# A change to a kernel

A Trainium2 kernel in raw Bass. Each change is traced through the code before it is run; then its result is given, and at the end why.

## The inputs

From the reference program:

~~~python
D_MODEL = 1024
BATCH = 1
SEQ = 512
DEPTH = 2
DEC_BATCH = 1
DEC_SEQ = 32
PAST_LEN = 128
CHUNK = 64
N_EVEN = (DEPTH + 1) // 2
N_ODD = DEPTH // 2
EPS = 1e-6
NEG_INF = -1e30
A_WIDTH = D_MODEL // 2
A_CONV = 3
B_HEADS = 8
B_KV_HEADS = 2
B_HEAD_DIM = 64
IDX_HEADS = 8
IDX_DIM = 32
TOPK_MAX = 256
Q_BLOCK = 128
REL_BUCKETS = 32
REL_MAX_DIST = 128
RNN_WIDTH = D_MODEL
RNN_BLOCKS = 8
RNN_BLOCK = RNN_WIDTH // RNN_BLOCKS
C_CONV = 4
RG_C = 8.0
MEM_LEN = 256
X_HEADS = 4
X_HEAD_DIM = D_MODEL // X_HEADS
D_FF = 2816
F_CONV = 3
EVEN_SIZES = (A_WIDTH, A_WIDTH, A_WIDTH, B_HEADS * B_HEAD_DIM, B_KV_HEADS * B_HEAD_DIM,
              B_KV_HEADS * B_HEAD_DIM, IDX_HEADS * IDX_DIM, IDX_DIM, IDX_HEADS)
EVEN_IN = 3 * A_WIDTH + B_HEADS * B_HEAD_DIM + 2 * B_KV_HEADS * B_HEAD_DIM + IDX_HEADS * IDX_DIM + IDX_DIM + IDX_HEADS
EVEN_OUT = A_WIDTH + B_HEADS * B_HEAD_DIM
kernel_name = "hybrid_streaming_conv_dsa_rglru_step"
~~~

The reference program's inputs, by name, type and shape:

~~~text
x_prompt: float32 [1, 512, 1024]
x_sample: float32 [1, 32, 1024]
cache_b_k: float32 [1, 1, 128, 2, 64]
cache_b_v: float32 [1, 1, 128, 2, 64]
cache_b_kidx: float32 [1, 1, 128, 32]
state_a_conv: float32 [1, 1, 2, 512]
state_c_conv: float32 [1, 1, 3, 1024]
state_c_h: float32 [1, 1, 1024]
state_ffn_conv: float32 [2, 1, 2, 2816]
cache_mem_k: float32 [2, 1, 256, 4, 256]
cache_mem_v: float32 [2, 1, 256, 4, 256]
mem_prompt: float32 [1, 256, 1024]
rel_table: float32 [32, 8]
g_mix: float32 [2, 1024]
w_in_even: float32 [1, 1024, 2600]
a_conv_w: float32 [1, 3, 512]
b_q_norm: float32 [1, 64]
b_k_norm: float32 [1, 64]
w_out_even: float32 [1, 1024, 1024]
w_in_odd: float32 [1, 1024, 2048]
c_conv_w: float32 [1, 4, 1024]
c_conv_b: float32 [1, 1024]
c_w_a: float32 [1, 8, 128, 128]
c_b_a: float32 [1, 1024]
c_w_i: float32 [1, 8, 128, 128]
c_b_i: float32 [1, 1024]
c_lambda: float32 [1, 1024]
w_out_odd: float32 [1, 1024, 1024]
g_mem: float32 [2, 1024]
g_x: float32 [2, 1024]
w_xq: float32 [2, 1024, 1024]
w_xk: float32 [2, 1024, 1024]
w_xv: float32 [2, 1024, 1024]
x_q_norm: float32 [2, 256]
x_k_norm: float32 [2, 256]
w_xo: float32 [2, 1024, 1024]
g_ffn: float32 [2, 1024]
w_up: float32 [2, 1024, 5632]
f_conv_w: float32 [2, 3, 2816]
f_conv_b: float32 [2, 2816]
w_down: float32 [2, 2816, 1024]
~~~

## The kernel

This version passes the check below. Parts that the changes do not touch are left out, as marked.

~~~python
import math
from contextlib import ExitStack
import numpy as np
import concourse.bass as bass
from concourse import mybir
P = 128
PROMPT, GAP, SAMPLE = 512, 4, 32
SS = PROMPT + GAP
T = SS + SAMPLE
H = T // 2
D, KT = 1024, 8
PAST = 128
DEPTH = 2
HEADS, HD, IDX_HEADS, IDX_DIM = 8, 64, 8, 32
XHEADS, MEM = 4, 256
FF_T, HALF_T = 22, 11
KEYS = PROMPT + PAST + SAMPLE
EPS = 1e-6
NEG = -1e30
TAKEN = -3e38
CHUNK_MAX = HALF_T * P
F32 = mybir.dt.float32
F32R = mybir.dt.float32r
BF16 = mybir.dt.bfloat16
ALU = mybir.AluOpType
ACT = mybir.ActivationFunctionType
AXX = mybir.AxisListType.X
PAR_FIELDS = [("g_mix", 16), ("g_x", 16), ("g_ffn", 16), ("g_mem", 16), ("xq", 4), ("xk", 4), ("bq", 1),
              ("bk", 1), ("a_w", 12), ("c_w", 32), ("c_b", 8), ("ba", 8), ("bi", 8), ("lam", 8),
              ("f_w", 132), ("f_b", 44), ("a_hist", 16), ("c_hist", 32), ("f_hist", 176), ("h0", 8), ("eps", 1)]
PAR = {}
# ... lines 32 to 35 left out
PAR_COLS = _at
A_TILES = 4
EVEN_HEAD = 9
PHASES = [("in_even", EVEN_HEAD + 5 * A_TILES, 1024), ("mv0", 8, 1024), ("out_even", 8, 1024),
# ... lines 40 to 44 left out
C0, T0, COLS = {}, {}, []
_c = _t = 0
for _name, _n, _cols in PHASES:
    C0[_name], T0[_name] = _c, _t
# ... lines 49 to 51 left out
N_CHUNKS, N_EVICTS = _c, _t
MK_AT = [[("in_even", EVEN_HEAD + 5 * (_m // 2) + 1 + 2 * (_m % 2)) for _m in range(8)], [("gate", 2 * _m) for _m in range(8)]]
MKC = [[C0[_p] + _i for _p, _i in _row] for _row in MK_AT]
MKT = [[T0[_p] + _i for _p, _i in _row] for _row in MK_AT]
DVE_LO = range(C0["mv0"] + 2, C0["mv0"] + 8)
QTILES = [(128 * j, 128, 0, 128 * (j + 1), 0 if j == 0 else 16) for j in range(4)] + [(SS, SAMPLE, PROMPT, PAST + SAMPLE, 5)]
TOPK_TILES = [1, 2, 3, 4]
SC_OFF = {1: 0, 2: 256, 3: 640, 4: 1152}
MB_OFF = {0: 0, 1: 128, 2: 384, 3: 768, 4: 1280}
BIAS_OFF = {0: 384, 1: 256, 2: 128, 3: 0, 4: 256}
IDX_STEPS = [(j, h) for j in TOPK_TILES for h in range(IDX_HEADS)]
TOPK_ROUNDS = [(j, r) for j in TOPK_TILES for r in range(QTILES[j][4])]
UNITS = [(j, n, t) for j in range(5) for n in range(2) for t in range(4)]
STD_USES = [("n", 0), ("m", 0)] + [("h", u) for u in range(9)] + [("n", 1)] + [("h", u) for u in range(9, 13)] + [
    ("n", 2), ("n", 3)] + [("h", u) for u in range(13, 17)] + [("n", 4)] + [("h", u) for u in range(17, 21)] + [("n", 5)]
HN0 = {"in_even": 0, "mk0": 5, "xq0": 9, "mk1": 13, "xq1": 17}
READS = {"in_even": 0, "xq0": 1, "up0a": 2, "in_odd": 3, "xq1": 4, "up1a": 5}
FEEDS = {"out_even": 1, "xo0": 2, "down0b": 3, "out_odd": 4, "xo1": 5}
XUNITS = [0, 1, 2, 4, 3]
HN_BEFORE = [0, 9, 13, 13, 17, 21]
GAIN = [("g_mix", 0), ("g_x", 0), ("g_ffn", 0), ("g_mix", 8), ("g_x", 8), ("g_ffn", 8)]
class Steps:
    def __init__(self):
        self.base, self.local = 0, 0
    def next(self):
        self.local += 1
        return self.base + self.local
    def enter(self, i, per_turn):
        self.saved, self.per_turn = self.base + self.local, per_turn
        self.base, self.local = self.saved + i * per_turn, 0
    def leave(self, turns):
        assert self.local == self.per_turn, (self.local, self.per_turn)
        self.base, self.local = self.saved + turns * self.per_turn, 0
def build(nc, a, o, scratch, bands):
    ctx = ExitStack()
    with ctx:
        def at(name, shape, dt, offset):
            return nc.alloc_sbuf_tensor_at(name, shape, dt, offset=offset)
        def size(shape, dt):
            n = 2 if dt == BF16 else 4
            for s in shape[1:]:
                n *= s
            return -(-n // 32) * 32
        def pack(start, limit, items):
            out = []
            for name, shape, dt in items:
                out.append(at(name, shape, dt, start))
                start += size(shape, dt)
            assert start <= limit, (items[0][0], start, limit)
            return out
        tile_b = size([P, T], F32)
        X_AT = 16512
        XHL_AT = X_AT + KT * T * 4
        HHL_AT = XHL_AT + 2 * KT * T * 4
        HALF_B = size([P, HALF_T, T], F32)
        W_AT = HHL_AT + 2 * HALF_B
        C_AT = W_AT + 6 * CHUNK_MAX * 4
        END = 229344
        X = at("X", [P, KT, T], F32, X_AT)
        XH, XL = pack(XHL_AT, HHL_AT, [("XH", [P, KT, T], F32R), ("XL", [P, KT, T], F32R)])
        HH, HL = pack(HHL_AT, W_AT, [("HH", [P, HALF_T, T], F32R), ("HL", [P, HALF_T, T], F32R)])
        HTAIL, LTAIL = HHL_AT + KT * T * 4, HHL_AT + HALF_B + KT * T * 4
        WRAW = pack(W_AT, C_AT, [("WRAW0", [P, CHUNK_MAX], F32), ("WRAW1", [P, CHUNK_MAX], F32)])
        WHI = pack(W_AT + 2 * CHUNK_MAX * 4, C_AT, [("WHI0", [P, CHUNK_MAX], F32R), ("WHI1", [P, CHUNK_MAX], F32R)])
        WLO = pack(W_AT + 4 * CHUNK_MAX * 4, C_AT, [("WLO0", [P, CHUNK_MAX], F32R), ("WLO1", [P, CHUNK_MAX], F32R)])
        consts = [("RSTD", [P, T], F32), ("PR", [P, PAR_COLS], F32), ("CST", [P, 512], F32), ("CSTB", [P, 256], BF16),
                  ("RM", [P, MEM], F32), ("RMC", [P, 2], F32), ("SP", [P, 8], F32), ("NSP", [P, 2, 8], F32),
                  ("SPT", [P, 4, 8], F32), ("HB", [P, 16], F32), ("GQ", [P, 1], F32),
                  ("FST", [P, FF_T, 4], F32), ("AST", [P, 4, 4], F32), ("CSTATE", [P, 8, 6], F32),
                  ("HST", [P, 8, 2], F32), ("STAT", [P, 4, 40], F32)]
        M_AT = C_AT + sum(size(s, d) for _, s, d in consts)
        RSTD, PR, CST, CSTB, RM, RMC, SP, NSP, SPT, HB, GQ, FST, AST, CSTATE, HST, STAT = pack(C_AT, M_AT, consts)
        IDENT, ONES_D, ONES_X, ONES_B = (CST[:, 128 * i:128 * i + 128] for i in range(4))
        S_AT = M_AT + 4 * 8192
        MK, MV, CK, CV = pack(M_AT, S_AT, [("MK", [P, 8, MEM], F32), ("MV", [P, 2, D], F32), ("CK", [P, 8, MEM], F32),
                                           ("CV", [P, 2, D], F32)])
        MRAW = at("MRAW", [P, 8, MEM], F32, M_AT)
        SQ, SQA, STD = pack(S_AT, END, [("SQ", [P, 2, T], F32), ("SQA", [P, T], F32), ("STD", [P, T], F32)])
        S2 = S_AT + size([P, 2, T], F32) + 2 * tile_b
        IQ, KI, WQ = pack(M_AT + 8192, M_AT + 2 * 8192, [("IQ", [P, 2, T], F32), ("KI", [P, KEYS], F32), ("WQ", [P, 5, 8], F32)])
# ... lines 132 to 134 left out
        EB = at("EB", [P, 8, 512], F32, M_AT + 2 * 8192)
        BT, OH, RT, MSQ = pack(M_AT + 2 * 8192, S_AT, [("BT", [8, 640], F32), ("OH", [32, 640], F32),
                                                       ("RT", [32, 8], F32), ("MSQ", [P, 8, MEM], F32)])
        LG = at("LG", [P, 3, 512], F32, HTAIL)
        UB, CB = pack(HTAIL, HHL_AT + HALF_B, [("UB", [P, 552], F32), ("CB", [P, T], F32)])
        RL, YC = pack(LTAIL, W_AT, [("RL", [P, 2, 512], F32), ("YC", [P, T], F32)])
        KWB = at("KWB", [P, T], F32, HTAIL + 2208)
        PTS = at("PTS", [P, 2, 4, 4, P], F32, XHL_AT)
        MH = [at("MH0", [P, 8, MEM], F32R, HHL_AT + A_TILES * T * 4), at("MH1", [P, 8, MEM], F32R, M_AT + 2 * 8192)]
        ML = [at("ML0", [P, 8, MEM], F32R, HHL_AT + HALF_B + A_TILES * T * 4), at("ML1", [P, 8, MEM], F32R, M_AT + 3 * 8192)]
        QX = at("QX", [P, 8, T], F32, S2)
        PX0, PX1 = at("PX0", [P, 4, MEM], F32, HTAIL), at("PX1", [P, 4, MEM], F32, LTAIL)
        PTX = at("PTX", [P, 2, 2, 512], F32, XHL_AT)
        GB, YB, GE, H32 = pack(S2, END, [("GB", [P, 552], F32), ("YB", [P, T], F32), ("GE", [P, T], F32),
                                         ("H32", [P, T], F32)])
        RB, RA, RCV = pack(S2, END, [("RB", [P, 8, T], F32), ("RA", [P, 2, T], F32), ("RCV", [P, 552], F32)])
        RG = at("RG", [P, 8, T], F32, HHL_AT)
        RM2, RU = pack(HTAIL, HHL_AT + HALF_B, [("RM2", [P, 2, T], F32), ("RU", [P, T], F32)])
        RIG = at("RIG", [P, 2, T], F32, LTAIL)
        XHf, HHf, MHf = XH[:].bitcast(F32), HH[:].bitcast(F32), [m[:].bitcast(F32) for m in MH]
        WHIf = [w[:].bitcast(F32) for w in WHI]
        PS = nc.alloc_psum_tensor("PS", [P, 2, 2, 512], F32)
        AX = nc.alloc_psum_tensor("AX", [P, 4, 512], F32)
        PSB = PS[:].rearrange("p s h n -> p (s h) n")
        def score_bank(s, h):
            return PS[:, s % 2, h, :] if s else AX[:, 2 + h, :]
        def sem(name):
            return ctx.enter_context(nc.semaphore(name))
        raw_landed = [sem("raw_landed0"), sem("raw_landed1")]
        hi_done, lo_done, chunk_done, evicted = sem("hi_done"), sem("lo_done"), sem("chunk_done"), sem("evicted")
# ... lines 165 to 168 left out
        v_step, pool_init = sem("v_step"), sem("pool_init")
        xh_ready, xl_ready, sq_ready, sq_summed = sem("xh_ready"), sem("xl_ready"), sem("sq_ready"), sem("sq_summed")
        ssq_done, std_ready, std_read = sem("ssq_done"), sem("std_ready"), sem("std_read")
        hn_sq, hn_sum, hn_mm, hn_std, hn_out = sem("hn_sq"), sem("hn_sum"), sem("hn_mm"), sem("hn_std"), sem("hn_out")
# ... lines 173 to 176 left out
        mb_ready, yc_ready, yh_even, yl_even = sem("mb_ready"), sem("yc_ready"), sem("yh_even"), sem("yl_even")
        qk_done, lg_ready, exp_done, p_ready = sem("qk_done"), sem("lg_ready"), sem("exp_done"), sem("p_ready")
        pt_done, pt_read, pv_done = sem("pt_done"), sem("pt_read"), sem("pv_done")
        xs_done, xnm, xexp, xp, xt_done = sem("xs_done"), sem("xnm"), sem("xexp"), sem("xp"), sem("xt_done")
        xt_read, xpv_done, xyh, xyl = sem("xt_read"), sem("xpv_done"), sem("xyh"), sem("xyl")
        gb_ready, gconv0, gconv, gelu_done = sem("gb_ready"), sem("gconv0"), sem("gconv"), sem("gelu_done")
        hh_ready, hl_ready = sem("hh_ready"), sem("hl_ready")
# ... lines 184 to 187 left out
        def par(name, i=0, n=1):
            if isinstance(i, int):
                return PR[:, PAR[name][0] + i:PAR[name][0] + i + n]
            return PR[:, bass.ds(i + PAR[name][0], n)]
        def halves(ap):
            return ap.rearrange("p (h n) -> p h n", h=2)
        LEN = {p[0]: p[1] for p in PHASES}
        def key_mean(u):
            return AX[:, 0, :] if u < HN0["mk1"] else PS[:, MKT[1][0] % 2, 1, :]
        block = ctx.enter_context(nc.Block())
        @block.sync
        def _(sp):
            def load(c, src, cols, parity):
                if not isinstance(c, int) or c >= 2:
                    sp.wait_ge(lo_done, c - 1)
                sp.dma_start(WRAW[parity][:, 0:cols], src).then_inc(raw_landed[parity], 16)
            def stream(ph, first=0, last=None):
                c0 = C0[ph] + first
                with sp.Fori(0, ((LEN[ph] if last is None else last) - first) // 2) as i:
                    for k in range(2):
                        src = a["w_" + ph][i * 2 + (first + k)] if ph != "gate" else (a["w_gx"], a["w_gate"])[k][i]
                        load(i * 2 + (c0 + k), src, COLS[c0 + k], (c0 + k) % 2)
            def store(dst, src):
                sp.dma_start(dst, src).then_inc(out_stored, 16)
                return 1
# ... lines 213 to 280 left out
            def lo(c, cols, parity):
                pool.wait_ge(hi_done, c + 1)
                pool.tensor_tensor(WLO[parity][:, 0:cols], WRAW[parity][:, 0:cols], WHIf[parity][:, 0:cols],
                                   ALU.subtract).then_inc(lo_done, 1)
            def unused_columns(first, last):
                pool.memset(HHf[:, first:last, PROMPT:SS], 0.0).then_inc(pool_init, 1)
                pool.memset(HL[:].bitcast(F32)[:, first:last, PROMPT:SS], 0.0).then_inc(pool_init, 1)
# ... lines 288 to 309 left out
        def _(act):
            def hi(c, parity, cols, turn):
                act.wait_ge(raw_landed[parity], turn * 16 + 16)
                if not isinstance(c, int) or c >= 2:
                    act.wait_ge(chunk_done, c - 1)
                act.activation(WHI[parity][:, 0:cols], WRAW[parity][:, 0:cols], ACT.Copy).then_inc(hi_done, 1)
            def ahead(c):
                if c + 2 < N_CHUNKS:
                    hi(c + 2, c % 2, COLS[c + 2], (c + 2) // 2)
            def norm_tile(norm, m, k):
                g, g0 = GAIN[norm]
                if not isinstance(m, int) or 8 * norm + m >= 2:
                    act.wait_ge(sq_summed, m + (8 * norm - 1))
                act.activation(XH[:, m, :], X[:, m, :], ACT.Copy, scale=par(g, m + g0)).then_inc(xh_ready, 1)
                act.activation(SQ[:, k, :], X[:, m, :], ACT.Square).then_inc(sq_ready, 1)
            def std_free(use):
                at_ = STD_USES.index(use)
                if at_:
                    act.wait_ge(std_read, at_)
            def std(norm):
                act.wait_ge(ssq_done, norm + 1)
                std_free(("n", norm))
                act.activation(halves(STD[:]), AX[:, 0:2, 0:H], ACT.Sqrt, bias=par("eps")).then_inc(std_ready, 1)
            def head_square(u, src, ready):
                act.wait_ge(evicted, ready)
                if u:
                    act.wait_ge(hn_mm, u)
                dst = SQ[:, 0, :] if u < 5 else SQ[:, :, 0:MEM] if src.shape[-1] == MEM else SQ[:]
                act.activation(dst, src, ACT.Square).then_inc(hn_sq, 1)
            def head_std(u, memory):
                act.wait_ge(hn_mm, u + 1)
                std_free(("h", u))
                out, src = (STD[:, 0:MEM], key_mean(u)[:, 0:MEM]) if memory else (halves(STD[:]), AX[:, 0:2, 0:H])
                act.activation(out, src, ACT.Sqrt, bias=par("eps")).then_inc(hn_std, 1)
            def residual(ph):
                norm, c0, t0 = FEEDS.get(ph), C0[ph], T0[ph]
                def tile(m, k):
                    if norm is not None:
                        act.wait_ge(evicted, m + (t0 + 1))
                        norm_tile(norm, m, k)
                with act.Fori(0, LEN[ph] // 2 - 1) as i:
                    for k in range(2):
                        c = c0 + 2 + k
                        hi(i * 2 + c, c % 2, COLS[c], i + c // 2)
                        tile(i * 2 + k, k)
                for m in (LEN[ph] - 2, LEN[ph] - 1):
                    ahead(c0 + m)
                    tile(m, m % 2)
            def memory_high(l, m):
                if m == 0:
                    act.wait_ge(mem_landed, 16 * (l + 1))
                act.activation(MH[l][:, m, :], MRAW[:, m, :], ACT.Copy, scale=par("g_mem", 8 * l + m)).then_inc(mh_ready, 1)
            def key_square(l, hd):
                head_square(HN0[f"mk{l}"] + hd, MK[:, 2 * hd:2 * hd + 2, :], MKT[l][2 * hd + 1] + 1)
# ... lines 364 to 402 left out
            def conv_high(t):
                act.wait_ge(yc_ready, t + 1)
                act.activation(HH[:, t, :], YC[:], ACT.Copy).then_inc(yh_even, 1)
# ... lines 406 to 439 left out
            def evict_o(j):
                q0, nq = QTILES[j][0:2]
                act.wait_ge(pv_done, 2 * j + 2)
                src = AX[:, 2 + j % 2, 0:512].rearrange("p (t q) -> p t q", t=4)[:, :, 0:nq]
                act.activation(HH[:, 4:8, q0:q0 + nq], src, ACT.Copy).then_inc(yh_even, 1)
            for s in range(len(UNITS) + 5):
                if s < len(UNITS):
# ... lines 447 to 449 left out
                    act.activation(LG[0:nq, s % 3, 0:nk], LG[0:nq, s % 3, 0:nk], ACT.Exp, scale=-1.0,
                                   bias=STAT[0:nq, 0, s:s + 1], accum_out=STAT[0:nq, 1, s:s + 1]).then_inc(exp_done, 1)
                if 2 <= s < len(UNITS) + 2:
                    evict_pt(s - 2)
# ... lines 454 to 456 left out
            def cross(l):
                c0, u0, t0 = C0[f"xq{l}"], HN0[f"xq{l}"], T0[f"xq{l}"]
                ahead(c0)
                std(READS[f"xq{l}"])
                b = 5 * l
                def exponentials(s):
                    nq, px = (P if XUNITS[s] < 4 else SAMPLE), (PX0, PX1)[s % 2]
                    act.wait_ge(xnm, b + s + 1)
                    if s >= 2:
                        act.wait_ge(xt_done, b + s - 1)
                    for i in range(4):
                        act.activation(px[0:nq, i, :], score_bank(s, i // 2)[0:nq, 256 * (i % 2):256 * (i % 2) + 256],
                                       ACT.Exp, scale=1.0 / 16, bias=STAT[0:nq, 2, 4 * s + i:4 * s + i + 1],
                                       accum_out=STAT[0:nq, 3, 4 * s + i:4 * s + i + 1]).then_inc(xexp, 1)
                for hd in range(XHEADS):
                    ahead(c0 + 2 * hd + 1)
                    head_square(u0 + hd, QX[:, 2 * hd:2 * hd + 2, :], t0 + 2 * hd + 2)
                    if hd == 2:
                        exponentials(0)
                    if hd < XHEADS - 1:
                        ahead(c0 + 2 * hd + 2)
                        head_std(u0 + hd, False)
                for s in range(1, 7):
                    if s < 5:
                        exponentials(s)
                    if s < 6:
                        v = s - 1
                        act.wait_ge(xt_done, b + v + 1)
                        if v >= 2:
                            act.wait_ge(xpv_done, b + v - 1)
                        if XUNITS[v] < 4:
                            act.activation(PTX[:, v % 2, :, :], AX[:, 0:2, :], ACT.Copy).then_inc(xt_read, 1)
                        else:
                            act.activation(PTX[:, v % 2, 0, 0:256], AX[:, 0, 0:256], ACT.Copy).then_inc(xt_read, 1)
                    if s == 1:
                        head_std(u0 + XHEADS - 1, False)
                    if s >= 2:
                        v, u = s - 2, XUNITS[s - 2]
                        act.wait_ge(xpv_done, b + v + 1)
                        if u < 4:
                            act.activation(HH[:, 2 * u:2 * u + 2, 0:PROMPT], AX[:, 2:4, :], ACT.Copy).then_inc(xyh, 1)
                        else:
                            act.activation(HH[:, 0:8, SS:T], AX[:, 2, 0:256].rearrange("p (m q) -> p m q", q=SAMPLE),
                                           ACT.Copy).then_inc(xyh, 1)
            def ffn_up(l, half):
                ph = f"up{l}{half}"
                c0, t0, f0 = C0[ph], T0[ph], HALF_T * "ab".index(half)
                q0 = FF_T * l + f0
                def tile(f, between):
                    act.wait_ge(gb_ready, f + (q0 + 1))
                    act.activation(YB[:], GB[:, 4:552], ACT.Identity, scale=par("f_w", f * 3 + (3 * q0 + 2)),
                                   bias=par("f_b", f + q0)).then_inc(gconv0, 1)
                    act.wait_ge(gconv, f + (q0 + 1))
                    act.activation(GE[:], YB[:], ACT.Gelu_apprx_tanh).then_inc(gelu_done, 1)
                    between()
                    act.wait_ge(evicted, f * 2 + (t0 + 2))
                    act.activation(HH[:, f, :], H32[:], ACT.Copy).then_inc(hh_ready, 1)
                ahead(c0)
                if half == "a":
                    std(READS[ph])
                tile(0, lambda: ahead(c0 + 1))
                with act.Fori(0, HALF_T - 2) as i:
                    hi(i * 2 + (c0 + 4), c0 % 2, 1024, i + (c0 + 4) // 2)
                    tile(i + 1, lambda: hi(i * 2 + (c0 + 5), (c0 + 1) % 2, 1024, i + (c0 + 5) // 2))
                ahead(c0 + 20)
                tile(HALF_T - 1, lambda: ahead(c0 + 21))
            def softplus():
                act.activation(SP[:], par("lam", 0, 8), ACT.Abs).then_inc(lam_a, 1)
                act.wait_ge(lam_a, 1)
                act.activation(SP[:], SP[:], ACT.Exp, scale=-1.0).then_inc(lam_a, 1)
# ... lines 527 to 589 left out
        def _(pe):
            def product(out, wh, wl, xh, xl, start, stop):
                for w, xs, first, last in ((wh, xh, start, False), (wh, xl, False, False), (wl, xh, False, stop)):
                    for dst, x in zip(out, xs):
                        ins = pe.matmul(dst, w, x, start=first, stop=last)
                return ins
            def chunk(c, parity, t, slot, kt, rh, rl, ready=None, base=0, skip=0):
# ... lines 597 to 599 left out
                for k in range(kt):
# ... lines 601 to 604 left out
                    ins = product([PS[:, slot, i, 0:c_.stop - c_.start] for i, c_ in enumerate(cut)],
                                  WHI[parity][:, w], WLO[parity][:, w], [rh[:, k, c_] for c_ in cut],
                                  [rl[:, k, c_] for c_ in cut], k == 0, k == kt - 1)
                ins.then_inc(chunk_done, 1)
            def linear(ph, kt, rh, rl, ready, base, behind_first=None, first=0):
                c0, t0, n = C0[ph], T0[ph], LEN[ph]
                for m in (0, 1):
                    chunk(c0 + m, (c0 + m) % 2, t0 + m, (t0 + m) % 2, kt, rh, rl, ready if m == 0 else None, base)
                    if m == 0 and behind_first:
                        behind_first()
                with pe.Fori(1, n // 2) as i:
                    for k in range(2):
                        chunk(i * 2 + (c0 + k), (c0 + k) % 2, i * 2 + (t0 + k), (t0 + k) % 2, kt, rh, rl)
            def mean_square(norm):
                pe.wait_ge(sq_summed, 8 * norm + 8)
                if HN_BEFORE[norm]:
                    pe.wait_ge(hn_std, HN_BEFORE[norm])
                for i in range(2):
                    ins = pe.matmul(AX[:, i, 0:H], ONES_D, SQA[:, i * H:(i + 1) * H], start=True, stop=True)
                ins.then_inc(ssq_done, 1)
            def head_mean(u):
                if u < 5:
                    pe.wait_ge(hn_sq, u + 1)
                    cuts, src, ones = [(0, H), (H, T)], SQ[:, 0, :], ONES_B
                else:
                    pe.wait_ge(hn_sum, u - 4)
                    cuts = [(0, MEM)] if 5 <= u < 9 or 13 <= u < 17 else [(0, H), (H, T)]
                    src, ones = SQA[:], ONES_X
                if u:
                    pe.wait_ge(hn_std, u)
                for i, (lo_, hi_) in enumerate(cuts):
                    out = key_mean(u) if cuts[0][1] == MEM else AX[:, i, :]
                    ins = pe.matmul(out[:, 0:hi_ - lo_], ones, src[:, lo_:hi_], start=True, stop=True)
                ins.then_inc(hn_mm, 1)
            c0, t0 = C0["in_even"], T0["in_even"]
            def even_chunk(i):
                chunk(c0 + i, (c0 + i) % 2, t0 + i, (t0 + i) % 2, KT, XH, XL, xl_ready if i == 0 else None, 0)
# ... lines 642 to 680 left out
            def key_chunk(l, m):
                c, t = MKC[l][m], MKT[l][m]
                chunk(c, c % 2, t, t % 2, KT, MH[l], ML[l], ml_ready if m == 0 else None, 8 * l, COLS[c] - 1024)
# ... lines 684 to 756 left out
            def cross(l):
# ... lines 758 to 760 left out
                def scores(s):
                    u = XUNITS[s]
                    if s == 0 and l:
                        pe.wait_ge(xyl, b)
                    if s == 1:
                        pe.wait_ge(evicted, t0 + 8)
                    if s >= 3:
                        pe.wait_ge(xexp, 4 * (b + s) - 4)
                    pe.wait_ge(hn_out, u0 + min(u, 3) + 1)
                    if u == 4:
                        pe.wait_ge(cache_landed, 32 * (l + 1))
                    for i in range(4):
                        bank, cols = score_bank(s, i // 2), slice(256 * (i % 2), 256 * (i % 2) + 256)
                        for d in range(2):
                            if u < 4:
                                ins = pe.matmul(bank[:, cols], QX[:, 2 * u + d, P * i:P * i + P], MK[:, 2 * u + d, :],
                                                start=d == 0, stop=d == 1)
                            else:
                                ins = pe.matmul(bank[0:SAMPLE, cols], QX[:, 2 * i + d, SS:T], CK[:, 2 * i + d, :],
                                                start=d == 0, stop=d == 1)
                    ins.then_inc(xs_done, 1)
                def turn(s):
                    px = (PX0, PX1)[s % 2]
                    pe.wait_ge(xp, b + s + 1)
                    if s:
                        pe.wait_ge(xt_read, b + s)
                    if s < 2:
                        pe.wait_ge(hn_std, u0 + 3 + s)
                    for i in range(4):
                        for mb in range(2):
                            if XUNITS[s] < 4:
                                ins = pe.transpose(AX[:, mb, P * i:P * i + P], px[:, i, P * mb:P * mb + P], IDENT)
                            else:
                                at_ = 32 * (2 * i + mb)
                                ins = pe.transpose(AX[:, 0, at_:at_ + 32], px[0:32, i, P * mb:P * mb + P], IDENT[0:32, 0:32])
                    ins.then_inc(xt_done, 1)
                def values(s):
                    u = XUNITS[s]
                    pe.wait_ge(xt_read, b + s + 1)
                    if s or l:
                        pe.wait_ge(xyl, b + s)
                    if u < 4:
                        for d in range(2):
                            for mb in range(2):
                                ins = pe.matmul(AX[:, 2 + d, :], MV[:, mb, P * (2 * u + d):P * (2 * u + d) + P],
                                                PTX[:, s % 2, mb, :], start=mb == 0, stop=mb == 1)
                    else:
                        for m in range(8):
                            for mb in range(2):
                                at_ = 32 * (2 * (m // 2) + mb)
                                ins = pe.matmul(AX[:, 2, 32 * m:32 * m + 32], CV[:, mb, P * m:P * m + P],
                                                PTX[:, s % 2, 0, at_:at_ + 32], start=mb == 0, stop=mb == 1)
                    ins.then_inc(xpv_done, 1)
                for m in range(8):
                    chunk(c0 + m, (c0 + m) % 2, t0 + m, (t0 + m) % 2, KT, XH, XL, xl_ready if m == 0 else None, 8 * norm)
                    if m == 0:
                        mean_square(norm)
                    if m in (2, 4, 6):
                        head_mean(u0 + m // 2 - 1)
                    if m == 5:
                        scores(0)
                scores(1)
                turn(0)
                scores(2)
                pe.wait_ge(xt_read, b + 1)
                head_mean(u0 + 3)
                values(0)
                turn(1)
                for s in range(3, 5):
# ... lines 830 to 868 left out
        def _(dve):
            steps = Steps()
            def link(ins):
                ins.then_inc(v_step, 1)
                dve.wait_ge(v_step, steps.next())
            def norm_tile(norm, m, k):
                g, g0 = GAIN[norm]
                dve.wait_ge(xh_ready, m + (8 * norm + 1))
                dve.scalar_tensor_tensor(XL[:, m, :], X[:, m, :], par(g, m + g0), XHf[:, m, :], ALU.mult,
                                         ALU.subtract).then_inc(xl_ready, 1)
                dve.wait_ge(sq_ready, m + (8 * norm + 1))
                if not isinstance(m, int) or 8 * norm + m:
                    dve.wait_ge(sq_summed, m + 8 * norm)
                dve.tensor_tensor(SQA[:], SQA[:], SQ[:, k, :], ALU.add).then_inc(sq_summed, 1)
            def zero_sum(norm):
                if norm:
                    dve.wait_ge(ssq_done, norm)
                    dve.wait_ge(hn_out, HN_BEFORE[norm])
                link(dve.memset(SQA[:], 0.0))
            def rstd(norm):
                dve.wait_ge(std_ready, norm + 1)
                dve.reciprocal(RSTD[:], STD[:]).then_inc(std_read, 1)
                dve.wait_ge(std_read, STD_USES.index(("n", norm)) + 1)
            def evict(c, t, slot, dst, wait=True):
                dve.wait_ge(chunk_done, c + 1)
                dve.tensor_tensor(halves(dst), PS[:, slot, :, 0:H], halves(RSTD[:]), ALU.mult).then_inc(evicted, 1)
            def head_sum(u, cols):
                dve.wait_ge(hn_sq, u + 1)
                dve.wait_ge(hn_out, u)
                dve.tensor_tensor(SQA[:, 0:cols], SQ[:, 0, 0:cols], SQ[:, 1, 0:cols], ALU.add).then_inc(hn_sum, 1)
            def head_rstd(u, cols):
                dve.wait_ge(hn_std, u + 1)
                if 0 < u < 5:
                    dve.wait_ge(hn_out, u)
                dve.reciprocal(SQA[:, 0:cols], STD[:, 0:cols]).then_inc(std_read, 1)
                dve.wait_ge(std_read, STD_USES.index(("h", u)) + 1)
            def memory_low(l, m):
                dve.wait_ge(mh_ready, 8 * l + m + 1)
                dve.scalar_tensor_tensor(ML[l][:, m, :], MRAW[:, m, :], par("g_mem", 8 * l + m), MHf[l][:, m, :], ALU.mult,
                                         ALU.subtract).then_inc(ml_ready, 1)
# ... lines 909 to 922 left out
            def even(i, dst):
                evict(c0 + i, t0 + i, (t0 + i) % 2, dst)
# ... lines 925 to 971 left out
            def topk(n):
                for _ in range(min(n, len(rounds))):
                    j, r = rounds.pop(0)
                    nq, nk, turns = QTILES[j][1], QTILES[j][3], QTILES[j][4]
                    sc = SC[0:nq, SC_OFF[j]:SC_OFF[j] + nk]
                    link(dve.max(M8[0:nq, :], sc))
                    link(dve.match_replace(sc, M8[0:nq, :], sc, TAKEN))
                    if r == turns - 1:
                        dve.tensor_scalar(MB[0:nq, MB_OFF[j]:MB_OFF[j] + nk], sc, TAKEN * 0.5, NEG, ALU.is_gt,
                                          ALU.mult).then_inc(mb_ready, 1)
            def key_tile(l, m):
                dve.wait_ge(chunk_done, MKC[l][m] + 1)
                dve.tensor_tensor(MK[:, m, :], PS[:, MKT[l][m] % 2, 0, 0:MEM], RM[:], ALU.mult).then_inc(evicted, 1)
            def key_head(l, hd):
                head_rstd(HN0[f"mk{l}"] + hd, MEM)
                for d in range(2):
                    ins = dve.scalar_tensor_tensor(MK[:, 2 * hd + d, :], MK[:, 2 * hd + d, :], par("xk", 2 * l + d),
                                                   SQA[:, 0:MEM], ALU.mult, ALU.mult)
                ins.then_inc(hn_out, 1)
            def memory_values(l, ch):
                dve.wait_ge(chunk_done, C0[f"mv{l}"] + 4 * ch + 4)
                for mb in range(2):
                    ins = dve.tensor_scalar(MV[:, mb, 512 * ch:512 * ch + 512], PS[:, (T0[f"mv{l}"] + ch) % 2, mb, :],
                                            RMC[:, mb:mb + 1], None, ALU.mult)
                ins.then_inc(evicted, 1)
            def conv_low(t):
                dve.wait_ge(yh_even, t + 1)
                dve.tensor_tensor(HL[:, t, :], YC[:], HHf[:, t, :], ALU.subtract).then_inc(yl_even, 1)
                dve.wait_ge(yl_even, t + 1)
# ... lines 1001 to 1044 left out
            for s in range(len(UNITS) + 5):
# ... lines 1046 to 1063 left out
                if s >= 12 and (s - 12) % 8 == 0:
# ... lines 1065 to 1067 left out
                    src = AX[:, 2 + j % 2, 0:512].rearrange("p (t q) -> p t q", t=4)[:, :, 0:nq]
                    dve.tensor_tensor(HL[:, 4:8, q0:q0 + nq], src, HHf[:, 4:8, q0:q0 + nq], ALU.subtract).then_inc(yl_even, 1)
            def residual(ph):
                c0, t0, norm = C0[ph], T0[ph], FEEDS.get(ph)
                if norm is not None:
                    zero_sum(norm)
                with dve.Fori(0, LEN[ph] // 2) as i:
                    for k in range(2):
                        m = i * 2 + k
                        dve.wait_ge(chunk_done, m + (c0 + 1))
                        dve.tensor_tensor(halves(X[:, m, :]), PS[:, (t0 + k) % 2, :, 0:H], halves(X[:, m, :]), ALU.add).then_inc(evicted, 1)
                        if norm is not None:
                            dve.wait_ge(evicted, m + (t0 + 1))
                            norm_tile(norm, m, k)
            residual("out_even")
            def cross(l):
                c0, t0, u0 = C0[f"xq{l}"], T0[f"xq{l}"], HN0[f"xq{l}"]
                rstd(READS[f"xq{l}"])
                def query_head(hd):
                    head_rstd(u0 + hd, T)
                    for d in range(2):
                        ins = dve.scalar_tensor_tensor(QX[:, 2 * hd + d, :], QX[:, 2 * hd + d, :], par("xq", 2 * l + d),
                                                       SQA[:], ALU.mult, ALU.mult)
                    ins.then_inc(hn_out, 1)
                b = 5 * l
                def normalise(s):
                    nq, px = (P if XUNITS[s] < 4 else SAMPLE), (PX0, PX1)[s % 2]
                    dve.wait_ge(xexp, 4 * (b + s) + 4)
                    rs = STAT[0:nq, 3, 4 * s:4 * s + 4]
                    link(dve.reciprocal(rs, rs))
                    dve.tensor_tensor(px[0:nq, :, :], px[0:nq, :, :], rs.unsqueeze(2).to_broadcast([nq, 4, MEM]),
                                      ALU.mult).then_inc(xp, 1)
                def maximum(s):
                    nq = P if XUNITS[s] < 4 else SAMPLE
                    dve.wait_ge(xs_done, b + s + 1)
                    src = (PS[0:nq, s % 2, :, :] if s else AX[0:nq, 2:4, :]).rearrange("p h (i n) -> p (h i) n", i=2)
                    nm = STAT[0:nq, 2, 4 * s:4 * s + 4]
                    link(dve.tensor_reduce(nm, src, AXX, ALU.max, negate=True))
                    dve.tensor_scalar(nm, nm, 1.0 / 16, None, ALU.mult).then_inc(xnm, 1)
                def low_part(s):
                    u = XUNITS[s]
                    dve.wait_ge(xyh, b + s + 1)
                    if u < 4:
                        dve.tensor_tensor(HL[:, 2 * u:2 * u + 2, 0:PROMPT], AX[:, 2:4, :], HHf[:, 2 * u:2 * u + 2, 0:PROMPT],
                                          ALU.subtract).then_inc(xyl, 1)
                    else:
                        dve.tensor_tensor(HL[:, 0:8, SS:T], AX[:, 2, 0:256].rearrange("p (m q) -> p m q", q=SAMPLE),
                                          HHf[:, 0:8, SS:T], ALU.subtract).then_inc(xyl, 1)
                for hd in range(XHEADS):
                    evict(c0 + 2 * hd, t0 + 2 * hd, (t0 + 2 * hd) % 2, QX[:, 2 * hd, :])
                    if hd == 3:
                        normalise(0)
                    elif hd:
                        query_head(hd - 1)
                    evict(c0 + 2 * hd + 1, t0 + 2 * hd + 1, (t0 + 1) % 2, QX[:, 2 * hd + 1, :])
                    if hd == 3:
                        query_head(2)
                    head_sum(u0 + hd, T)
                    if hd == 2:
                        maximum(0)
                maximum(1)
                for s in range(2, 8):
                    if s < 6:
                        normalise(s - 1)
                    if s >= 3:
                        low_part(s - 3)
                    if s < 5:
                        maximum(s)
                    if s == 2:
                        query_head(XHEADS - 1)
            def ffn_up(l, half):
                ph = f"up{l}{half}"
                c0, t0, f0 = C0[ph], T0[ph], HALF_T * "ab".index(half)
                q0 = FF_T * l + f0
                if half == "a":
                    link(dve.memset(GB[:, 0:4], 0.0))
                    rstd(READS[ph])
                with dve.Fori(0, HALF_T) as f:
                    steps.enter(f, 2)
                    dve.wait_ge(chunk_done, f * 2 + (c0 + 1))
                    dve.tensor_tensor(halves(GB[:, 4:552]), PS[:, t0 % 2, :, 0:H], halves(RSTD[:]), ALU.mult).then_inc(evicted, 1)
                    dve.wait_ge(evicted, f * 2 + (t0 + 1))
                    dve.tensor_copy(FST[:, f + f0, 0:2], GB[:, 2 + PROMPT:4 + PROMPT])
                    dve.tensor_copy(FST[:, f + f0, 2:4], GB[:, 550:552])
                    dve.tensor_copy(GB[:, SS + 2:SS + 4], par("f_hist", f * 4 + 4 * q0, 2)).then_inc(gb_ready, 1)
                    dve.wait_ge(gconv0, f + (q0 + 1))
                    link(dve.scalar_tensor_tensor(YB[:], GB[:, 3:551], par("f_w", f * 3 + (3 * q0 + 1)), YB[:], ALU.mult, ALU.add))
                    dve.scalar_tensor_tensor(YB[:], GB[:, 2:550], par("f_w", f * 3 + 3 * q0), YB[:], ALU.mult,
                                             ALU.add).then_inc(gconv, 1)
                    dve.wait_ge(gelu_done, f + (q0 + 1))
                    link(dve.tensor_tensor(GE[:], GE[:], RSTD[:], ALU.mult))
                    dve.wait_ge(chunk_done, f * 2 + (c0 + 2))
                    dve.tensor_tensor(halves(H32[:]), PS[:, (t0 + 1) % 2, :, 0:H], halves(GE[:]), ALU.mult).then_inc(evicted, 1)
                    dve.wait_ge(hh_ready, f + (q0 + 1))
                    dve.tensor_tensor(HL[:, f, :], H32[:], HHf[:, f, :], ALU.subtract).then_inc(hl_ready, 1)
                steps.leave(HALF_T)
# ... lines 1164 to 1250 left out
def _feature_major(x, np_):
    return np_.ascontiguousarray(x.T.reshape(-1, P, x.shape[0]).transpose(1, 0, 2))
def _tokens_up(y, cols):
    return y[:, :, cols].transpose(2, 1, 0).reshape(-1, y.shape[0] * y.shape[1])
def _chunks(w, kt):
    k, m = w.shape
    return w.reshape(kt, P, m // P, P).transpose(2, 1, 0, 3).reshape(m // P, P, kt * P)
# ... lines 1258 to 1271 left out
def kernel(**inputs):
# ... lines 1273 to 1279 left out
    def tokens(prompt, sample):
        gap = zeros((GAP, prompt.shape[1]), np.float32)
        return _feature_major(cat([prompt, gap, sample], 0), np)
# ... lines 1283 to 1288 left out
    def cols(v):
        return v.reshape(-1, P).T
    def taps(w):
        return w.reshape(w.shape[0], -1, P).transpose(2, 1, 0).reshape(P, -1)
    def hist(s):
        s = cat([s, zeros((4 - s.shape[0], s.shape[1]), np.float32)], 0)
        return taps(s)
# ... lines 1296 to 1339 left out
    ins = {k: nc.dram_tensor(f"in_{k}", v.shape, mybir.dt.from_np(v.dtype), kind="ExternalInput").ap()
# ... lines 1341 to 1344 left out
    outs = {k: nc.dram_tensor(f"out_{k}", s, F32, kind="ExternalOutput").ap() for k, s in shapes.items()}
    scratch = nc.dram_tensor("bias_vectors", (8, 640), F32, kind="Internal").ap()
    bands = nc.dram_tensor("bias_bands", (HEADS, P, 512), F32, kind="Internal").ap()
# ... lines 1348 to 1350 left out
    def state(s, first, n):
        return s[:, :, first:first + n].transpose(2, 1, 0).reshape(1, 1, n, -1)
# ... lines 1353 to 1365 left out
~~~

## The check

Each version is built for the chip and then run in the instruction-level simulator with its race detector on. The run must end, and the outputs must be finite and agree with the reference within bounds. A version can fail by a data race, a semaphore race, a deadlock, NaN or inf, wrong values, a read of memory that it has not written, or a refusal by the build. The simulator fills memory that was never written with NaN and refuses most reads of bytes that still belong to an earlier tile. The race detector takes semaphore waits and drains, with what follows from them, as order. Queue order serves between TensorE's matmuls and transposes, except in the row-tile case below; on another engine it does not order a compute instruction's write after an earlier compute instruction's read, whatever the distance. It also counts as data races, when nothing orders them, two engines on one PSUM bank and 32-partition quadrant, reads included; two matmuls from different row tiles of one tiling mode into one bank and quadrant; and two Pool instructions in which different Q7 cores both read or both write the same 16 partitions, the cores being counted from each operand's start partition. A wait on an engine's compute instruction covers its earlier compute instructions. Most reads of SBUF or PSUM bytes last written under another tensor's name are refused, padding included.

## Change 1, to the kernel above

~~~diff
--- before.py
+++ after.py
@@ -22,6 +22,7 @@
 F32 = mybir.dt.float32
 F32R = mybir.dt.float32r
 BF16 = mybir.dt.bfloat16
+I32 = mybir.dt.int32
 ALU = mybir.AluOpType
 ACT = mybir.ActivationFunctionType
 AXX = mybir.AxisListType.X
@@ -62,8 +63,11 @@
 IDX_STEPS = [(j, h) for j in TOPK_TILES for h in range(IDX_HEADS)]
 TOPK_ROUNDS = [(j, r) for j in TOPK_TILES for r in range(QTILES[j][4])]
 UNITS = [(j, n, t) for j in range(5) for n in range(2) for t in range(4)]
-STD_USES = [("n", 0), ("m", 0)] + [("h", u) for u in range(9)] + [("n", 1)] + [("h", u) for u in range(9, 13)] + [
-    ("n", 2), ("n", 3)] + [("h", u) for u in range(13, 17)] + [("n", 4)] + [("h", u) for u in range(17, 21)] + [("n", 5)]
+STD_USES = [("n", 0), ("m", 0)] + [("h", u) for u in range(9)] + [("n", 2), ("n", 3)] + [
+    ("h", u) for u in range(13, 17)] + [("n", 5)]
+STD_NORMS = [0, 2, 3, 5]
+XNORMS = [1, 4]
+XCOL = 400
 HN0 = {"in_even": 0, "mk0": 5, "xq0": 9, "mk1": 13, "xq1": 17}
 READS = {"in_even": 0, "xq0": 1, "up0a": 2, "in_odd": 3, "xq1": 4, "up1a": 5}
 FEEDS = {"out_even": 1, "xo0": 2, "down0b": 3, "out_odd": 4, "xo1": 5}
@@ -118,9 +122,10 @@
                   ("RM", [P, MEM], F32), ("RMC", [P, 2], F32), ("SP", [P, 8], F32), ("NSP", [P, 2, 8], F32),
                   ("SPT", [P, 4, 8], F32), ("HB", [P, 16], F32), ("GQ", [P, 1], F32),
                   ("FST", [P, FF_T, 4], F32), ("AST", [P, 4, 4], F32), ("CSTATE", [P, 8, 6], F32),
-                  ("HST", [P, 8, 2], F32), ("STAT", [P, 4, 40], F32)]
+                  ("HST", [P, 8, 2], F32), ("STAT", [P, 4, 40], F32),
+                  ("XE", [P, 5], F32), ("RS", [P, XHEADS, 5], F32), ("RT5", [P, 2, 5], F32)]
         M_AT = C_AT + sum(size(s, d) for _, s, d in consts)
-        RSTD, PR, CST, CSTB, RM, RMC, SP, NSP, SPT, HB, GQ, FST, AST, CSTATE, HST, STAT = pack(C_AT, M_AT, consts)
+        RSTD, PR, CST, CSTB, RM, RMC, SP, NSP, SPT, HB, GQ, FST, AST, CSTATE, HST, STAT, XE, RS, RT5 = pack(C_AT, M_AT, consts)
         IDENT, ONES_D, ONES_X, ONES_B = (CST[:, 128 * i:128 * i + 128] for i in range(4))
         S_AT = M_AT + 4 * 8192
         MK, MV, CK, CV = pack(M_AT, S_AT, [("MK", [P, 8, MEM], F32), ("MV", [P, 2, D], F32), ("CK", [P, 8, MEM], F32),
@@ -189,6 +194,9 @@
             if isinstance(i, int):
                 return PR[:, PAR[name][0] + i:PAR[name][0] + i + n]
             return PR[:, bass.ds(i + PAR[name][0], n)]
+        def query_scale(s):
+            u = XUNITS[s]
+            return RS[:, u, 0:4] if u < 4 else RS[:, :, 4]
         def halves(ap):
             return ap.rearrange("p (h n) -> p h n", h=2)
         LEN = {p[0]: p[1] for p in PHASES}
@@ -330,6 +338,14 @@
                 act.wait_ge(ssq_done, norm + 1)
                 std_free(("n", norm))
                 act.activation(halves(STD[:]), AX[:, 0:2, 0:H], ACT.Sqrt, bias=par("eps")).then_inc(std_ready, 1)
+            def query_tile(l, hd, d):
+                m = 2 * hd + d
+                src = PS[:, (T0[f"xq{l}"] + m) % 2, :, 0:H]
+                act.wait_ge(chunk_done, C0[f"xq{l}"] + m + 1)
+                act.activation(halves(QX[:, m, :]), src, ACT.Copy, scale=par("xq", 2 * l + d))
+                if d == 0:
+                    act.wait_ge(*((hn_sum, HN0[f"xq{l}"] + hd - 5) if hd else (sq_summed, 8 * READS[f"xq{l}"] + 8)))
+                act.activation(halves(SQ[:, d, :]), src, ACT.Square).then_inc(evicted, 1)
             def head_square(u, src, ready):
                 act.wait_ge(evicted, ready)
                 if u:
@@ -457,7 +473,6 @@
             def cross(l):
                 c0, u0, t0 = C0[f"xq{l}"], HN0[f"xq{l}"], T0[f"xq{l}"]
                 ahead(c0)
-                std(READS[f"xq{l}"])
                 b = 5 * l
                 def exponentials(s):
                     nq, px = (P if XUNITS[s] < 4 else SAMPLE), (PX0, PX1)[s % 2]
@@ -466,16 +481,16 @@
                         act.wait_ge(xt_done, b + s - 1)
                     for i in range(4):
                         act.activation(px[0:nq, i, :], score_bank(s, i // 2)[0:nq, 256 * (i % 2):256 * (i % 2) + 256],
-                                       ACT.Exp, scale=1.0 / 16, bias=STAT[0:nq, 2, 4 * s + i:4 * s + i + 1],
+                                       ACT.Exp, scale=query_scale(s)[0:nq, i:i + 1], bias=STAT[0:nq, 2, 4 * s + i:4 * s + i + 1],
                                        accum_out=STAT[0:nq, 3, 4 * s + i:4 * s + i + 1]).then_inc(xexp, 1)
                 for hd in range(XHEADS):
+                    query_tile(l, hd, 0)
                     ahead(c0 + 2 * hd + 1)
-                    head_square(u0 + hd, QX[:, 2 * hd:2 * hd + 2, :], t0 + 2 * hd + 2)
+                    query_tile(l, hd, 1)
+                    if hd < XHEADS - 1:
+                        ahead(c0 + 2 * hd + 2)
                     if hd == 2:
                         exponentials(0)
-                    if hd < XHEADS - 1:
-                        ahead(c0 + 2 * hd + 2)
-                        head_std(u0 + hd, False)
                 for s in range(1, 7):
                     if s < 5:
                         exponentials(s)
@@ -488,8 +503,6 @@
                             act.activation(PTX[:, v % 2, :, :], AX[:, 0:2, :], ACT.Copy).then_inc(xt_read, 1)
                         else:
                             act.activation(PTX[:, v % 2, 0, 0:256], AX[:, 0, 0:256], ACT.Copy).then_inc(xt_read, 1)
-                    if s == 1:
-                        head_std(u0 + XHEADS - 1, False)
                     if s >= 2:
                         v, u = s - 2, XUNITS[s - 2]
                         act.wait_ge(xpv_done, b + v + 1)
@@ -619,9 +632,20 @@
                 pe.wait_ge(sq_summed, 8 * norm + 8)
                 if HN_BEFORE[norm]:
                     pe.wait_ge(hn_std, HN_BEFORE[norm])
+                if norm in XNORMS:
+                    token_means(XCOL, ONES_D).then_inc(ssq_done, 1)
+                    return
                 for i in range(2):
                     ins = pe.matmul(AX[:, i, 0:H], ONES_D, SQA[:, i * H:(i + 1) * H], start=True, stop=True)
                 ins.then_inc(ssq_done, 1)
+            def token_means(col, ones):
+                for i, (q0, nq) in enumerate([(0, P), (P, P), (2 * P, P), (3 * P, P), (SS, SAMPLE)]):
+                    ins = pe.matmul(AX[0:nq, 0, col + i:col + i + 1], SQA[:, q0:q0 + nq], ones[:, 0:1], start=True, stop=True)
+                return ins
+            def query_mean(u, hd):
+                pe.wait_ge(hn_sum, u - 4)
+                pe.wait_ge(hn_std, u)
+                token_means(XCOL + 5 + 5 * hd, ONES_X).then_inc(hn_mm, 1)
             def head_mean(u):
                 if u < 5:
                     pe.wait_ge(hn_sq, u + 1)
@@ -816,14 +840,14 @@
                     if m == 0:
                         mean_square(norm)
                     if m in (2, 4, 6):
-                        head_mean(u0 + m // 2 - 1)
+                        query_mean(u0 + m // 2 - 1, m // 2 - 1)
                     if m == 5:
                         scores(0)
                 scores(1)
                 turn(0)
                 scores(2)
                 pe.wait_ge(xt_read, b + 1)
-                head_mean(u0 + 3)
+                query_mean(u0 + 3, 3)
                 values(0)
                 turn(1)
                 for s in range(3, 5):
@@ -884,16 +908,18 @@
                 if norm:
                     dve.wait_ge(ssq_done, norm)
                     dve.wait_ge(hn_out, HN_BEFORE[norm])
+                if norm in XNORMS:
+                    dve.memset(AX[:, 0, XCOL:XCOL + 25], 0.0)
                 link(dve.memset(SQA[:], 0.0))
             def rstd(norm):
-                dve.wait_ge(std_ready, norm + 1)
+                dve.wait_ge(std_ready, STD_NORMS.index(norm) + 1)
                 dve.reciprocal(RSTD[:], STD[:]).then_inc(std_read, 1)
                 dve.wait_ge(std_read, STD_USES.index(("n", norm)) + 1)
             def evict(c, t, slot, dst, wait=True):
                 dve.wait_ge(chunk_done, c + 1)
                 dve.tensor_tensor(halves(dst), PS[:, slot, :, 0:H], halves(RSTD[:]), ALU.mult).then_inc(evicted, 1)
             def head_sum(u, cols):
-                dve.wait_ge(hn_sq, u + 1)
+                dve.wait_ge(hn_sq, u + 1 if u < 9 else u - 3)
                 dve.wait_ge(hn_out, u)
                 dve.tensor_tensor(SQA[:, 0:cols], SQ[:, 0, 0:cols], SQ[:, 1, 0:cols], ALU.add).then_inc(hn_sum, 1)
             def head_rstd(u, cols):
@@ -1082,13 +1108,28 @@
             residual("out_even")
             def cross(l):
                 c0, t0, u0 = C0[f"xq{l}"], T0[f"xq{l}"], HN0[f"xq{l}"]
-                rstd(READS[f"xq{l}"])
-                def query_head(hd):
-                    head_rstd(u0 + hd, T)
-                    for d in range(2):
-                        ins = dve.scalar_tensor_tensor(QX[:, 2 * hd + d, :], QX[:, 2 * hd + d, :], par("xq", 2 * l + d),
-                                                       SQA[:], ALU.mult, ALU.mult)
+                norm = READS[f"xq{l}"]
+                def query_sum(hd):
+                    dve.wait_ge(evicted, t0 + 2 * hd + 2)
+                    dve.wait_ge(*((hn_mm, u0 + hd) if hd else (ssq_done, norm + 1)))
+                    dve.tensor_tensor(SQA[:], SQ[:, 0, :], SQ[:, 1, :], ALU.add).then_inc(hn_sum, 1)
+                def token_eps():
+                    link(dve.tensor_scalar(XE[:], AX[:, 0, XCOL:XCOL + 5], EPS, EPS * MEM, ALU.add, ALU.mult))
+                def query_rsqrt(hd):
+                    u, y, v, t = u0 + hd, RS[:, hd, :], RT5[:, 0, :], RT5[:, 1, :]
+                    col = XCOL + 5 + 5 * hd
+                    dve.wait_ge(hn_mm, u + 1)
+                    dve.scalar_tensor_tensor(v, AX[:, 0, col:col + 5], float(MEM), XE[:], ALU.mult, ALU.add).then_inc(hn_std, 1)
+                    dve.wait_ge(hn_std, u + 1)
+                    link(dve.tensor_scalar(y.bitcast(I32), v.bitcast(I32), -0.5, 1597463007.0, ALU.mult, ALU.add))
+                    for turn in range(3):
+                        link(dve.scalar_tensor_tensor(t, y, -0.5, v, ALU.mult, ALU.mult))
+                        link(dve.tensor_tensor(t, t, y, ALU.mult))
+                        ins = dve.scalar_tensor_tensor(y, t, 1.5, y, ALU.add, ALU.mult)
+                        if turn < 2:
+                            link(ins)
                     ins.then_inc(hn_out, 1)
+                    dve.wait_ge(hn_out, u + 1)
                 b = 5 * l
                 def normalise(s):
                     nq, px = (P if XUNITS[s] < 4 else SAMPLE), (PX0, PX1)[s % 2]
@@ -1103,7 +1144,7 @@
                     src = (PS[0:nq, s % 2, :, :] if s else AX[0:nq, 2:4, :]).rearrange("p h (i n) -> p (h i) n", i=2)
                     nm = STAT[0:nq, 2, 4 * s:4 * s + 4]
                     link(dve.tensor_reduce(nm, src, AXX, ALU.max, negate=True))
-                    dve.tensor_scalar(nm, nm, 1.0 / 16, None, ALU.mult).then_inc(xnm, 1)
+                    dve.tensor_tensor(nm, nm, query_scale(s)[0:nq, :], ALU.mult).then_inc(xnm, 1)
                 def low_part(s):
                     u = XUNITS[s]
                     dve.wait_ge(xyh, b + s + 1)
@@ -1114,17 +1155,15 @@
                         dve.tensor_tensor(HL[:, 0:8, SS:T], AX[:, 2, 0:256].rearrange("p (m q) -> p m q", q=SAMPLE),
                                           HHf[:, 0:8, SS:T], ALU.subtract).then_inc(xyl, 1)
                 for hd in range(XHEADS):
-                    evict(c0 + 2 * hd, t0 + 2 * hd, (t0 + 2 * hd) % 2, QX[:, 2 * hd, :])
                     if hd == 3:
                         normalise(0)
-                    elif hd:
-                        query_head(hd - 1)
-                    evict(c0 + 2 * hd + 1, t0 + 2 * hd + 1, (t0 + 1) % 2, QX[:, 2 * hd + 1, :])
-                    if hd == 3:
-                        query_head(2)
-                    head_sum(u0 + hd, T)
+                    query_sum(hd)
+                    if hd == 0:
+                        token_eps()
                     if hd == 2:
                         maximum(0)
+                    if hd < 3:
+                        query_rsqrt(hd)
                 maximum(1)
                 for s in range(2, 8):
                     if s < 6:
@@ -1134,7 +1173,7 @@
                     if s < 5:
                         maximum(s)
                     if s == 2:
-                        query_head(XHEADS - 1)
+                        query_rsqrt(XHEADS - 1)
             def ffn_up(l, half):
                 ph = f"up{l}{half}"
                 c0, t0, f0 = C0[ph], T0[ph], HALF_T * "ab".index(half)
~~~

### Trace

1. The hunks in order.
 - `I32` is added.
 - `STD_USES` loses norms 1 and 4 and heads 9..12 and 17..20. `STD_NORMS`, `XNORMS` and `XCOL = 400` are new.
 - `consts` gains `XE`, `RS` and `RT5`, which shifts `M_AT`.
 - `query_scale` returns views of `RS`.
 - ACT `query_tile` reads PS, writes `QX` and `SQ`, and increments `evicted`. ACT `cross` drops `std`, `head_square` and `head_std`, and Exp takes its scale from `RS`.
 - PE `token_means` and `query_mean` write AX bank 0, columns 400..424.
 - DVE `zero_sum` memsets those columns. The `std_ready` and `hn_sq` thresholds move.
 - DVE `query_sum`, `token_eps` and `query_rsqrt` replace `evict`, `head_sum` and `query_head`. `maximum` multiplies by `RS`.

2. Space. The three tensors take 32 + 96 + 64 = 192 bytes. In bytes, C_AT = 151168. The constants (559 PR columns summed from `PAR_FIELDS`) reach 9696, now 9888. M_AT is 161056, S_AT 193824 and S2 202624. The largest printed pack there is RB, RA, RCV: 17536 + 4384 + 2208 ends at 226752, below END = 229344. The packs of lines 132 to 134 are left out.

3. Do the counts on STD still agree? Uses are now n0, m0 and h0..h8 (indices 0..10), then n2 at 11. `std_free(("n", 2))` waits for `std_read` 11, which those eleven reciprocals give. ACT calls `std` for norms 0, 2, 3, 5, and DVE waits for `STD_NORMS.index(norm) + 1`, so norm 2 waits for 2. This agrees.

4. `hn_sq`: heads 0..8 give 9. Head 13 gives the tenth, and `head_sum` waits for `u - 3` = 10. `hn_sum`: u = 5..8 give 1..4 and `query_sum(0)` gives 5, while `query_mean(9, 0)` waits for `u - 4` = 5. Both agree.

5. `hn_std` now has two incrementing engines. Could a wait be met by the wrong one? ACT gives 1..9. DVE's tenth needs `hn_mm` 10, which needs PE's `pe.wait_ge(hn_std, u)` with 9. ACT's `head_std(13)` needs `hn_mm` 14, behind a PE wait for `hn_std` 13. The increments are chained.

6. `evicted` from ACT: can it mix with DVE's residual increments? The first xq0 chunk is given `xl_ready` with base 8·norm; all eight residual evictions precede the norm tiles. The next DVE evictions come after `query_sum(3)`, which waits for `evicted, t0 + 8`. The two groups are separated.

7. QX and SQ writers. For d = 0, hd = 0, SQ is overwritten after `sq_summed` 16, so DVE's last norm read is done. For hd = 1 it waits for `hn_sum` 5, the add of head 0. QX is read by PE after `hn_out` u0+1, which follows `query_rsqrt`, `hn_mm`, `hn_sum` and `evicted` t0+2; that increment sits on the Square behind the QX copy on ACT. SQA is rewritten after `ssq_done` or `hn_mm`. These close.

8. Arithmetic. Unit u < 4 is a head with token tiles i, and unit 4 is the sample over heads i; `RS[:, u, 0:4]` and `RS[:, :, 4]` match. v = 256·mean(q²) + 256·EPS·(ms + EPS), so its inverse root carries the old 1/16 and both norms. The seed `-0.5·bits + 1597463007` goes through fp32 arithmetic; rounding there is about 64 ulp, and three Newton turns remove it. The Trainium skill's VectorE page says integer operands are converted and exact only below 2^24, which a seed tolerates. Column 4 in partitions 32..127 is zeroed by the memset, giving v = 2.56e-10, finite. Each Newton instruction is followed by `link` or a wait.

9. Who else touches AX bank 0 when the memset runs? For norm 1, `zero_sum` waits for `hn_out` 9, so ACT's key means are read. The attention's last HL part on DVE reads AX after ACT's `evict_o`; the waits around it are partly left out. PE's next write comes after `sq_summed` 16, which covers the memset.

10. Bank 0 in `cross`, PE side, l = 0. At m = 0, `token_means(XCOL, ONES_D)` writes columns 400..404 and increments `ssq_done`. At m = 2, `query_mean(9, 0)` runs:
`pe.wait_ge(hn_sum, u - 4)`
`pe.wait_ge(hn_std, u)`
It then writes columns 405..409 of the same bank in all four quadrants. The waits are `hn_sum` 5 and `hn_std` 9.

11. DVE side, hd = 0: `query_sum(0)` waits for `evicted` t0+2 and `ssq_done` 2, and its add carries `.then_inc(hn_sum, 1)`, giving 5. Only after it comes `token_eps()`, which reads `AX[:, 0, XCOL:XCOL + 5]`. Is that read ordered before PE's write? `hn_sum` 5 covers DVE up to the add, not the following read. `hn_std` 9 came from ACT's head 8, long before. The link on `token_eps` raises `v_step`, for which the printed `query_mean` does not wait. Chunk 2 sits in front of it on PE; part of `chunk` is left out, but the slot it reuses is freed by ACT's `query_tile`, and no `evicted` increment in this stretch follows `token_eps`. The first DVE signal after the read that PE awaits is `hn_std` 10, for `query_mean(10, 1)`.

12. So the read of columns 400..404 by VectorE and the matmuls to 405..409 by TensorE have no order. The columns are disjoint, but the Trainium skill's PSUM page says any two engines on one bank and quadrant at once collide, whatever the address. Chunk 2's length may separate them in time, but that is not an order. With l = 1 it recurs: `hn_sum` 13, `hn_std` 17.

13. Later heads. `query_mean(10, 1)` waits for `hn_std` 10, incremented by the DVE instruction that reads head 0's column, so that pair is ordered. `turn(0)` overwrites bank 0 after `hn_std` u0+3, the read of head 2. `query_mean(12, 3)` follows `xt_read` b+1, and `turn(1)` waits for `hn_std` u0+4. These hold; only the first head's pair is open.

14. Deadlock. `maximum(0)` needs `scores(0)`, which needs `hn_out` u0+1 from `query_rsqrt(0)`, earlier on DVE. `normalise(0)` needs ACT's `exponentials(0)`, issued after `query_tile(2, 1)` and `ahead`. PE's `turn(0)` needs `query_rsqrt(2)`, which needs the m = 6 `query_mean`, ahead of it on PE. No cycle appears.

15. Weighing. Counts, buffers and arithmetic hold. The one fault is `token_eps` reading AX bank 0 after `query_sum(0)` has already released `query_mean` to write that bank. It is unordered on every schedule, so the forecast is a data race reported as a PSUM bank conflict in the first cross-attention. The smaller doubt is a builder refusal of the int32 seed instruction, which no printed line supports.

Verdict before the run: it fails with a data race (chance of passing: 10 in 100).

### Result

The version failed with a data race.

~~~text
PsumBankConflict: PSUM bank conflict (core 0): PE WRITE(AX) and the earlier DVE READ(AX) both use PSUM bank 4, partitions 0-31, and nothing orders them: the earlier instruction is DVE instruction #481 and engine PE is only synchronized with DVE instructions through #480.
Prior Instruction I-11000 : DVE TensorScalarPtr out=[dt.float32@XE_76_set:[[5, 128], [1, 5]]] in=[dt.float32@AX_set+400:[[2048, 128], [1, 5]], 0.000001, 0.000256] op0=AluOpType.add reverse0=False op1=AluOpType.mult reverse1=False apply_transpose=False is_tensor_scalar_addr=False is_scalar_tensor_tensor=False is_tensor_tensor_scan=False negate_second_output=False  update:S[v_step]++1
Current Instruction I-5151 :  PE Matmult wait:S[hn_std]>=9 out=[dt.float32@AX_set+405:[[2048, 128], [1, 1]]] in=[dt.float32@CST_62_set+256:[[512, 128], [1, 1]], dt.float32@SQA_85_set:[[548, 128], [1, 128]]] start_tensor_calc=True stop_tensor_calc=True tile_size=(128, 128) tile_position=(0, 0) 
~~~

## Trying a fix

Steps 11 and 12 found this fault. DVE instruction #481 is the `token_eps` read at `AX+400`; #480, the last one PE knows, is the add of `query_sum(0)`. PE's write at `AX+405`, waiting for `hn_std` 9, is the first `query_mean`. The read has to precede the signalling add, which orders both layers.

~~~diff
--- before.py
+++ after.py
@@ -1115,4 +1115,5 @@
                     dve.tensor_tensor(SQA[:], SQ[:, 0, :], SQ[:, 1, :], ALU.add).then_inc(hn_sum, 1)
                 def token_eps():
+                    dve.wait_ge(ssq_done, norm + 1)
                     link(dve.tensor_scalar(XE[:], AX[:, 0, XCOL:XCOL + 5], EPS, EPS * MEM, ALU.add, ALU.mult))
                 def query_rsqrt(hd):
@@ -1158,7 +1159,7 @@
                     if hd == 3:
                         normalise(0)
-                    query_sum(hd)
                     if hd == 0:
                         token_eps()
+                    query_sum(hd)
                     if hd == 2:
                         maximum(0)
~~~

`token_eps` now waits for `ssq_done`, reads columns 400..404 and is linked before the add that raises `hn_sum` to 5, or 13 in the second layer. PE's wait therefore covers the read. `ssq_done` comes from PE's `mean_square`, which needs nothing later on DVE, so no cycle arises; semaphore totals and space are unchanged. The remaining risk is a fault that the first one hid, such as the memset of bank 0 before norm 4, behind left-out lines, or the int32 seed. Chance of passing: 82 in 100.

The patched version passed the check.

The run confirms that reading before the `hn_sum` add cures the fault, though the patched version was not run on a chip. The read's overlap with `query_mean` is given up, and the add now also waits for `token_eps`. "The read has to precede the signalling add" is too strong: an increment on the read itself, awaited by `query_mean`, is another place to mend. The added `ssq_done` wait was not tested apart from the move.

## Why change 1 failed

The deciding rule is in the check's statement and the Trainium skill's PSUM page: the accesses of two engines to one bank and quadrant must be kept apart even at different addresses. Before the change ACT read the bank for `std`, and the chain `std_ready`, `rstd`, `evict`, squares, `hn_sum` put that read before `head_mean`.

On a chip an overlap would raise `PSUM_COLLISION` and mostly give the read wrong data.

The trace in hindsight. Steps 10 to 12 decided it.

Step 6 is false where it says "all eight residual evictions precede the norm tiles": in `residual` each eviction precedes its own norm tile, and only the last tile follows all eight. That the two groups stay apart follows from ACT's own wait for `evicted` before the last norm tile of its `residual`, ahead of any `query_tile`; the first chunk waiting for the last `xl_ready`, in lines of `chunk` that are left out, gives the same order.

Step 8 is false for head 3: "Column 4 in partitions 32..127 is zeroed by the memset, giving v = 2.56e-10". `turn(0)` transposes over all 512 columns and 128 partitions of the bank before `query_mean(12, 3)`, so column 424 there holds softmax values p, and v = 256·p + 2.56e-10. That is still finite, and `[0:nq]` leaves those rows unread.

Steps 9 and 11 rested partly on left-out lines. The patched version's pass settles the doubt over the int32 seed in step 15 for the builder and simulator.

To carry over. Different columns of the bank are no protection.
